# A change to a kernel

A Trainium2 kernel in Tile. Each change is traced through the code before it is run; then its result is given, and at the end why.

## The inputs

From the reference program:

~~~python
D_MODEL = 1024
BATCH = 1
SEQ = 256
DEPTH = 2
GRID_W = 64
ROPE_THETA = 10000.0
Q_BLOCK = 128
EPS = 1e-6
GQA_HEADS = 8
GQA_KV_HEADS = 2
GQA_GROUP = GQA_HEADS // GQA_KV_HEADS
GQA_HEAD_DIM = D_MODEL // 16
GQA_Q_W = GQA_HEADS * GQA_HEAD_DIM
GQA_KV_W = GQA_KV_HEADS * GQA_HEAD_DIM
MLA_HEADS = 8
MLA_NOPE_DIM = D_MODEL // 16
MLA_ROPE_DIM = D_MODEL // 32
MLA_V_DIM = D_MODEL // 16
MLA_QK_DIM = MLA_NOPE_DIM + MLA_ROPE_DIM
MLA_Q_RANK = (3 * D_MODEL) // 8
MLA_KV_RANK = D_MODEL // 4
MLA_OUT_W = MLA_HEADS * MLA_V_DIM
D_FF = 4 * D_MODEL
SPLIT_SIZES = (GQA_Q_W, GQA_KV_W, GQA_KV_W, MLA_Q_RANK, MLA_KV_RANK, MLA_ROPE_DIM, 2 * D_MODEL)
IN_W = sum(SPLIT_SIZES)
SPLIT_POINTS = [int(v) for v in np.cumsum(SPLIT_SIZES)[:-1]]
CHUNK = 64
RET_HEADS = 4
RET_DK = 64
RET_DV = 64
RET_THETA = 10000.0
DIFF_HEADS = 4
DIFF_DK = 64
DIFF_DV = 2 * DIFF_DK
ROPE_THETA_2 = 500000.0
ROPE_DIMS = DIFF_DK // 4
GLA_HEADS = 4
GLA_DK = 32
GLA_DV = 64
GLA_RANK = 16
N_GROUPS = 8
def setup_inputs(seed=0):
    out = dict(first_inputs(seed))
    for name, value in second_inputs(seed + 1).items():
        if name != "x":
            out[name + "_2"] = value
    return out
def setup_inputs(seed=0):
    import zlib
    import numpy as np
    out = dict(_drawn_inputs(seed))
    spreads = {}
    factors = {'b_mod_2': 2.992,
     'norm1_g_2': 8.0,
     'norm2_g_2': 5.113,
     'ret_norm_g_2': 8.0,
     'diff_q_g_2': 8.0,
     'diff_k_g_2': 8.0,
     'lam_q1_2': 8.0,
     'lam_k1_2': 8.0,
     'lam_q2_2': 8.0,
     'lam_k2_2': 8.0,
     'diff_sub_g_2': 8.0,
     'gla_w_a2_2': 3.653,
     'gla_b_a_2': 8.0,
     'gla_norm_g_2': 8.0,
     'router_b_2': 3.259}
    for name, (base, spread) in spreads.items():
        noise = np.random.default_rng([zlib.crc32(name.encode()), seed]).standard_normal(out[name].shape)
        drawn = base * np.exp(spread * noise) if base else spread * noise
        out[name] = jnp.asarray(drawn.astype(out[name].dtype))
    for name, factor in factors.items():
        out[name] = (out[name] * factor).astype(out[name].dtype)
    return out
~~~

## The kernel

This version passes the check below. Parts that the changes do not touch are left out, as marked.

~~~python
import math
from contextlib import ExitStack
import numpy as np
import concourse.bass as bass
import concourse.tile as tile
from concourse import mybir
from concourse._compat import with_exitstack
F = mybir.dt.float32
R = mybir.dt.float32r
BF = mybir.dt.bfloat16
I32 = mybir.dt.int32
U8 = mybir.dt.uint8
AF = mybir.ActivationFunctionType
OP = mybir.AluOpType
AX = mybir.AxisListType
PSUM = bass.MemoryType.PSUM
S, D, DEPTH, DFF = 256, 1024, 2, 4096
# ... lines 18 to 38 left out
def _rope_axial(dim):
# ... lines 40 to 48 left out
    sg = np.ones(dim, np.float32)
# ... lines 50 to 53 left out
def constants():
    b, b2 = Blob(), Blob()
    i = np.arange(128)
    b.add("ident", np.eye(128))
    b.add("ones", np.ones((128, 128)))
# ... lines 59 to 80 left out
        same = (i[:, None] // blk) == (i[None, :] // blk)
# ... lines 82 to 92 left out
    b.add("iota1", np.ones((128, 1)) * np.arange(1, 129)[None, :])
    b.add("gdesc", np.ones((128, 1)) * (8 - np.arange(8))[None, :])
    b.add("tri4", np.ones((128, 1)) * (np.arange(4)[None, :] < np.arange(4)[:, None]).reshape(1, 16))
    b.add("eidx", np.ones((128, 1)) * np.arange(32)[None, :])
    b.add("invf", np.ones((128, 1)) * _f32(INV_RET + INV_DIFF)[None, :])
    m8 = _f32(np.stack(masks, 1)).reshape(128, -1)
    return np.concatenate(b.parts, 1), np.concatenate(b2.parts, 1), m8, b.cols, b2.cols
VEC = [("pre_mix_g", 8), ("post_mix_g", 8), ("pre_ffn_g", 8), ("post_ffn_g", 8), ("q_a_norm_g", 3),
       ("kv_a_norm_g", 2), ("b_gate", 16), ("norm1_g_2", 8), ("b_mod_2", 48),
# ... lines 102 to 116 left out
def build(ctx, tc, I, out, cols, cols2, dbg=None):
# ... lines 118 to 120 left out
    cst = ctx.enter_context(tc.tile_pool(name="cst", bufs=1))
    big = ctx.enter_context(tc.tile_pool(name="big", bufs=1))
    wk = ctx.enter_context(tc.tile_pool(name="wk", bufs=1))
    ps = ctx.enter_context(tc.tile_pool(name="ps", bufs=1, space=PSUM))
    ctx.enter_context(tc.manual_schedule())
    def bank():
        return ps.tile([128, 512], F, name="bank", tag="bank", bufs=8)
    def mm(o, a, b, start, stop=False):
        pe.matmul(o, a, b, start=start, stop=stop, skip_group_check=True)
    def warm(n):
        p = bank()
        for _ in range(n):
            mm(p[:, :128], ident, ident, True, True)
    def small(w, dt=F, name="sm"):
        return wk.tile([128, w], dt, name=name, tag="sm%d" % w, bufs=6)
    def t2(shape=(128, 512), dt=F, name="t2"):
        return wk.tile(list(shape), dt, name=name, tag="t2", bufs=NT2)
# ... lines 138 to 143 left out
    tiles, when = {}, {}
    def add(name, src, k, n, split=None):
# ... lines 146 to 148 left out
    def pump():
        while st["issued"] < len(stream) and st["live"] + max(st["work"], st["reserve"]) < NSLOT:
            name, src, k, n, split = stream[st["issued"]]
            t = big.tile([128, k, n], F, name="w_" + name, tag="slot", bufs=NSLOT)
            if split == "turns":
                both.append((t, src))
                if len(both) == 2:
                    for ks, c in [(slice(a, a + TK), slice(0, n)) for a in range(0, k, TK)] if k == 8 else [
                            (slice(0, k), slice(0, 512)), *[(slice(a, a + KQ), slice(512, n)) for a in range(0, k, KQ)]]:
# ... lines 158 to 171 left out
    def slot(name, shape, dt=F):
        st["work"] += 1
        assert st["live"] + st["work"] <= NSLOT, (name, st)
        return big.tile(shape, dt, name=name, tag="slot", bufs=NSLOT)
# ... lines 176 to 202 left out
    def ahead(limit):
        while gst["next"] < min(limit, len(grans)):
# ... lines 205 to 209 left out
            hi = wk.tile([128, 512], R, name="wh", tag="wh", bufs=NSPLIT)
            lo = wk.tile([128, 512], R, name="wl", tag="wl", bufs=NSPLIT)
            act.activation(hi[:, :n], src, AF.Copy)
            gt[gst["next"]] = (hi, lo)
            low.append((lo[:, :n], src, hi[:, :n].bitcast(F), gst["next"]))
# ... lines 215 to 222 left out
    def gran(name, kk, c0):
        i = gst["use"]
        assert grans[i][:3] == (name, kk, c0), (grans[i], name, kk, c0)
        ahead(i + NSPLIT)
# ... lines 227 to 243 left out
    def tok_part(name, kk, c0, c1, ah, al, k, outs, start, stop):
        wh, wl = gran(name, kk, c0)
        n = c1 - c0
        for t in range(2):
            mm3(outs[t], ah[:, k, t * 128:(t + 1) * 128], al[:, k, t * 128:(t + 1) * 128],
                wh[:, :n], wl[:, :n], start, stop)
    def chan_part(name, kk, c0, c1, bh, bl, k, banks, start, stop):
        wh, wl = gran(name, kk, c0)
        for c in range((c1 - c0) // 128):
            o = banks[c // 2][:, (c % 2) * 256:(c % 2) * 256 + 256]
            s = start and c % 2 == 0
            sl = slice(c * 128, (c + 1) * 128)
            mm(o, wh[:, sl], bh[:, k], s)
            mm(o, wh[:, sl], bl[:, k], False)
            mm(o, wl[:, sl], bh[:, k], False, stop)
    x = cst.tile([128, 2, D], F, name="x")
    for t in range(2):
        nc.sync.dma_start(x[:, t], I["x"][t * 128:(t + 1) * 128, :])
    C = cst.tile([128, I["cst"].shape[1]], F, name="C")
    act.dma_start(C[:, :128], I["cst"][:, :128])
# ... lines 264 to 270 left out
    ident, ones, tri = K("ident"), K("ones"), K("tri")
    mhalf = cst.tile([128, 20], F, name="mhalf")
    pool.memset(mhalf, -0.5)
    vec = [cst.tile([128, NVEC], F, name="vec%d" % l) for l in range(DEPTH)]
    rows = cst.tile([128, DEPTH, NROW], F, name="rows")
    cact = cst.tile([128, 8], F, name="cact")
    def load_vec(l):
        raw = t2((128, 128), name="raw")
        pool.memset(raw, 0.0)
        for nm, w in VEC:
            o = VOFF[nm]
            if w == 1:
                for h in range(2):
                    nc.sync.dma_start(raw[o:o + 1, h * 64:h * 64 + 64], I[nm][l:l + 1, :])
                continue
            nc.sync.dma_start(raw[o:o + w, :], I[nm][l:l + 1, :].rearrange("o (r c) -> (o r) c", c=128))
        return raw
    def put_vec(l, raw):
        p = bank()
        mm(p[:, :128], raw, ident, True, True)
        dve.tensor_copy(vec[l], p[:, :NVEC])
    def load_rows():
        for nm, w in ROWS:
            o = ROFF[nm][0]
            src = I[nm]
            nc.sync.dma_start(rows[:, :, o:o + w], bass.AP(tensor=src.tensor, offset=src.offset, ap=[[0, 128], [w, DEPTH], [1, w]]))
    def load_col(ap):
        raw = wk.tile([8, 128], F, name="rcol", tag="dg", bufs=6)
        nc.sync.dma_start(raw, ap.rearrange("o (r c) -> (o r) c", c=128))
        return raw
    def put_col(raw):
        p = bank()
        mm(p[:, :8], raw, ident[:8, :8], True, True)
# ... lines 304 to 315 stand in the diff
        p = bank()
        mm(p[:, :8], crow, ident[:8, :8], True, True)
        cth = small(8)
        act.activation(cth, p[:, :8], AF.Tanh, scale=0.5)
        dve.scalar_tensor_tensor(cact, cth, 1.0, p[:, :8], op0=OP.add, op1=OP.mult)
        dve.tensor_scalar(cact, cact, 0.5, None, op0=OP.mult)
    def V(l, nm):
        o = VOFF[nm]
        return vec[l][:, o:o + dict(VEC)[nm]]
    def RW(l, nm):
        o, w = ROFF[nm]
        return rows[:, l, o:o + w]
    def sumsq(dst, src, on_act):
        junk = wk.tile([128, 512], BF, name="junk", tag="junk", bufs=1)
# ... lines 330 to 350 left out
    def diag(col, eng=None):
        d = wk.tile([128, 128], F, name="dg", tag="dg", bufs=6)
        (eng or dve).tensor_scalar(d, ident, col, None, op0=OP.mult)
        return d
    def to_pair(hi, lo, src, scale=None):
        if scale is None:
            act.activation(hi, src, AF.Copy)
            dve.tensor_tensor(lo, src, hi.bitcast(F), op=OP.subtract)
        else:
            act.activation(hi, src, AF.Copy, scale=scale)
            dve.scalar_tensor_tensor(lo, src, scale, hi.bitcast(F), op0=OP.mult, op1=OP.subtract)
# ... lines 362 to 364 left out
    def norm_steps(src, dg, n, hi, lo, A, B=None):
        for k0 in range(0, n, 2):
            p = bank()
            for k in range(k0, min(n, k0 + 2)):
                for t in range(2):
                    o = (k - k0) * 256 + t * 128
                    if dg is None:
                        pe.transpose(p[:, o:o + 128], src(t, k), ident)
# ... lines 373 to 375 left out
            for k in range(k0, min(n, k0 + 2)):
                s = p[:, (k - k0) * 256:(k - k0) * 256 + 256]
                if B is None:
                    to_pair(hi[:, k], lo[:, k], s, A[:, k:k + 1])
                    continue
                h = t2((128, 256), name="h")
                hs.append((k, h))
                if k % 2:
                    act.activation(h, s, AF.Identity, scale=A[:, k:k + 1], bias=B[:, k:k + 1])
                else:
                    dve.tensor_scalar(h, s, A[:, k:k + 1], B[:, k:k + 1], op0=OP.mult, op1=OP.add)
            for k, h in hs:
                act.activation(hi[:, k], h, AF.Copy)
                (pool if k % 2 else dve).tensor_tensor(lo[:, k], h, hi[:, k].bitcast(F), op=OP.subtract)
            yield
    def x_stats(steps=False):
        ss = small(4)
        def quarter(h, t):
            sumsq(ss[:, h * 2 + t:h * 2 + t + 1], x[:, t, h * 512:(h + 1) * 512], True)
        def total():
            s2 = small(2)
            pool.tensor_tensor(s2, ss[:, 0:2], ss[:, 2:4], op=OP.add)
            return rstd(s2, D)
        parts = [lambda h=h, t=t: quarter(h, t) for h in range(2) for t in range(2)]
# ... lines 400 to 403 left out
        return total()
    def x_chunk(t, k):
        return x[:, t, k * 128:(k + 1) * 128]
    def x_hat(dst):
        r = x_stats()
        ahead(gst["use"] + NSPLIT)
        for h in range(2):
            for t in range(2):
                sl = slice(h * 512, (h + 1) * 512)
                if t:
                    dve.tensor_scalar(dst[:, t, sl], x[:, t, sl], r[:, t:t + 1], None, op0=OP.mult)
# ... lines 415 to 422 stand in the diff
            mm(p[:, t * 128:(t + 1) * 128], ones, diag(r[:, t:t + 1], pool), True, True)
        row = wk.tile([128, 256], F, name="trow", tag="brow", bufs=1)
        dve.tensor_copy(row, p[:, :256])
        return row
    def bcast_row(col):
        r = wk.tile([128, D], F, name="brow", tag="brow", bufs=1)
        for h in range(2):
            p = bank()
            for k in range(4):
                mm(p[:, k * 128:(k + 1) * 128],
                   col[:, h * 4 + k:h * 4 + k + 1].to_broadcast([128, 128]), ident, True, True)
            if h:
                act.activation(r[:, 512:], p, AF.Copy)
# ... lines 436 to 438 left out
    class Post:
        def __init__(self, acc, gain):
            self.acc, self.gain = acc, gain
            self.ss, self.ag = small(4), {}
        def half(self, h):
            for t in range(2):
                sumsq(self.ss[:, h * 2 + t:h * 2 + t + 1], self.acc[t][h], True)
            for t in range(2):
                self.ag[h, t] = t2(name="ag")
                dve.tensor_tensor(self.ag[h, t], self.acc[t][h], self.gain[:, h * 512:(h + 1) * 512], op=OP.mult)
        def add(self, sq=None):
# ... lines 450 to 453 left out
            r = rstd(s2, D)
            if sq is not None:
                pool.tensor_tensor(r, r, sq[0], op=OP.mult)
            for h in range(2):
                for t in range(2):
                    sl = slice(h * 512, (h + 1) * 512)
                    dve.scalar_tensor_tensor(x[:, t, sl], self.ag[h, t], r[:, t:t + 1], x[:, t, sl], op0=OP.mult, op1=OP.add)
    def next_norm(steps, n=2):
        for _ in range(n):
            next(steps)
        def before(k):
            if 1 <= k <= 4 - n:
                next(steps)
        return before
    modc = [cst.tile([128, 48], F, name="modc%d" % l) for l in range(DEPTH)]
    mod_q, mod_late = [], []
    def mod_tail(keep=0):
# ... lines 471 to 483 stand in the diff
    def mod_ops():
        while True:
            if not mod_q or gst["use"] < when.get("mod%d_%d" % mod_q[0], 1 << 30) + DELAY:
                if side and st["ffn"]:
                    next(side[0], None)
                yield
                continue
            l, s = mod_q.pop(0)
            nm = "mod%d_%d" % (l, s)
            w = tiles[nm]
            mod_tail(NACC - 1)
            acc = wk.tile([128, 512], F, name="macc", tag="macc", bufs=NACC)
            dve.tensor_scalar(acc, w[:, 0], cact[:, 0:1], None, op0=OP.mult)
            yield
            for k in range(1, 8):
                dve.scalar_tensor_tensor(acc, w[:, k], cact[:, k:k + 1], acc, op0=OP.mult, op1=OP.add)
                if k == 7:
                    done(nm)
                    mod_late.append((l, s, acc))
# ... lines 503 to 514 left out
    NACC = 2
# ... lines 516 to 520 left out
    ms = iter(range(12 * DEPTH))
    def m():
        j, s = divmod(next(ms), 12)
        add("mod%d_%d" % (j, s), kp(I["w_mod_2"][j])[:, :, s * 512:(s + 1) * 512], 8, 512)
        mod_q.append((j, s))
    def stream_first(l):
        w = kp(I["w_in"][l])
# ... lines 528 to 531 left out
        add("kvup%d" % l, kp(I["w_kv_up"][l]), 2, 1024, full(2, 1024))
        add("qup%d" % l, kp(I["w_q_up"][l]), 3, 768, full(3, 768, 384))
# ... lines 534 to 538 left out
        add("ba%d" % l, kp(I["w_branch_a"][l]), 4, 1024, half)
        m()
        add("bb%d" % l, kp(I["w_branch_b"][l]), 4, 1024, half)
        for h in range(2):
            add("wo%d_%d" % (l, h), kp(I["w_o"][l])[:, :, h * 512:(h + 1) * 512], 8, 512, full(8, 512))
        up, dn = kp(I["w_ffn_up"][l]), kp(I["w_ffn_down"][l])
# ... lines 545 to 566 left out
    def attention(n, qk, heads_of, pair, vsrc, fill):
        Sb, PD, PT, full_, PS, cnt = {}, {}, {}, [], {}, {}
        for i in range(n + 4):
            if i < n:
                Sb[i] = qk(i)
            for h in full_:
                s = t2((128, 2, 256), name="PTs")
                src = PT.pop(h).rearrange("p (k q) -> p k q", k=2)
                if (h + h // 4) % 2:
                    act.activation(s, src, AF.Copy)
# ... lines 577 to 580 left out
            ahead(gst["use"] + NSPLIT)
# ... lines 582 to 595 left out
            if not 0 <= u < n:
                continue
# ... lines 598 to 608 left out
    def first_layer(l):
# ... lines 610 to 614 left out
        rx = []
# ... lines 616 to 618 left out
        before = next_norm(norm_steps(x_chunk, None, 8, uh, ul, V(l, "pre_mix_g") if l else put_col(st["first"])), 2 if l else 1)
        if l == 0:
            act.dma_start(C[:, 128:], I["cst"][:, 128:])
# ... lines 622 to 631 left out
        for i, a, b in IN_TILES:
# ... lines 633 to 635 left out
            for k in range(8):
                if i == 1:
                    before(k)
                    if k == 2:
                        later(*stats[:-1], lambda: rx.append(stats[-1]()))
                tok_part("in%d_%d" % (l, i), k, 0, b - a, uh, ul, k, [q[:, :b - a] for q in o], k == 0, k == 7)
                if i == 0 and k == 2 and l == 0:
                    for j in range(DEPTH):
# ... lines 644 to 651 left out
            for t in range(2):
                act.activation(Z[:, t, a:b], o[t][:, :b - a], AF.Copy, scale=rx[0][:, t:t + 1])
            if i == 2:
                rbc = row_of(rx[0])
# ... lines 656 to 710 left out
        for t in range(2):
            for h in range(2):
                kv = ok[t][h].rearrange("p (h e) -> p h e", e=128)
                act.activation(kb4[:, t, h * 4:h * 4 + 4, 0:64], kv[:, :, 0:64], AF.Copy, scale=r4[:, 2 + t:3 + t])
                act.activation(vb4[:, t, h * 4:h * 4 + 4, :], kv[:, :, 64:128], AF.Copy, scale=r4[:, 2 + t:3 + t])
# ... lines 716 to 721 left out
        for t in range(2):
            for h in range(2):
                act.activation(qb[:, t, h * 384:(h + 1) * 384], oq[t][h][:, :384], AF.Copy, scale=r4[:, t:t + 1])
        free(1)
        ra = t2((128, 2, 8, 32), name="ra")
# ... lines 727 to 735 left out
        for (o, i_) in ((0, 8), (8, 0)):
            for t in range(2):
                v = lambda a, z: a[:, t].rearrange("p h (w e) -> p h w e", w=2)[:, :, :, z:z + 8]
                sn = sinB[:, t, :].rearrange("p (w e) -> p w e", w=2)[:, :, o:o + 8]
                pool.tensor_tensor(v(ra, o), v(qb4[:, :, :, 64:96], i_), sn[:, None].to_broadcast([128, 8, 2, 8]), op=OP.mult)
        pool.tensor_tensor(qb4[:, :, :, 64:96], qb4[:, :, :, 64:96], cosB[:, :, None, :].to_broadcast([128, 2, 8, 32]), op=OP.mult)
        pool.tensor_tensor(qb4[:, :, :, 64:96], qb4[:, :, :, 64:96], ra, op=OP.add)
        G = slot("G", [128, 16, 256])
# ... lines 744 to 748 left out
        def gate(g):
# ... lines 750 to 760 left out
            def turned(b):
                for c in range(2):
                    j = g * 4 + b * 2 + c
                    act.activation(G[:, j], tg[b][:, c], AF.Tanh, scale=0.5, bias=hb[:, j:j + 1])
# ... lines 765 to 778 left out
        for t in range(2):
            p = bank()
            for a in range(4):
                pe.transpose(p[:, a * 128:(a + 1) * 128], sq[:, t, 2 * a:2 * a + 2, :], ident)
            act.activation(qT[:, :, t * 128:(t + 1) * 128], p.rearrange("p (a q) -> p a q", a=4), AF.Copy, scale=0.125)
        p = bank()
        for t in range(2):
            pe.transpose(p[:, t * 128:(t + 1) * 128], sq[:, t, 8:10, :], ident)
# ... lines 787 to 795 left out
        def lat_t(h):
            p = bank()
            for t in range(2):
                pe.transpose(p[:96, t * 128:(t + 1) * 128], qb4[:, t, h, :], ident)
                pe.transpose(p[:96, 256 + t * 128:256 + (t + 1) * 128], kb4[:, t, h, :], ident)
            A2[h] = t2((128, 2, 256), name="A2")
            src = p[:96, :].rearrange("p (a q) -> p a q", a=2)
            if h % 2:
                act.activation(A2[h][:96], src, AF.Copy)
# ... lines 805 to 859 left out
        for g in range(2):
# ... lines 861 to 864 left out
            def merge(o, c):
                tb = t2((128, 2, 256), name="tb")
                hi, lo = MG[:, 0, c:c + 2], MG[:, 1, c:c + 2]
                def low():
                    dve.scalar_tensor_tensor(lo, tb, 0.5, hi.bitcast(F), op0=OP.mult, op1=OP.subtract)
                return [lambda: dve.scalar_tensor_tensor(tb, G[:, 8 + c:10 + c], 1.0, o, op0=OP.add, op1=OP.mult),
                        lambda: pool.tensor_tensor(tb, TA[:, c:c + 2], tb, op=OP.add),
                        lambda: act.activation(hi, tb, AF.Copy, scale=0.5), low]
# ... lines 873 to 878 left out
        acc = [[None, None], [None, None]]
        post = Post(acc, gain)
        for h in range(2):
            for t in range(2):
                acc[t][h] = bank()
            for k in range(8):
# ... lines 885 to 889 left out
                tok_part("wo%d_%d" % (l, h), k, 0, 512, MG[:, 0], MG[:, 1], k, [acc[0][h], acc[1][h]], k == 0, k == 7)
# ... lines 891 to 901 left out
        before = next_norm(norm_steps(x_chunk, None, 8, uh, ul, V(l, "pre_ffn_g")))
        H = slot("H", [128, 2, 2, 4, 256], R)
        def up(j):
# ... lines 905 to 911 left out
            def evac(b):
                hh = t2(name="hh")
                hi, lo = (H[:, j % 2, q, b * 2:b * 2 + 2] for q in range(2))
                return [lambda: act.activation(hh, o[b], AF.Relu), lambda: act.activation(hh, hh, AF.Square),
                        lambda: act.activation(hi, hh, AF.Copy),
                        lambda: dve.tensor_tensor(lo, hh, hi.bitcast(F), op=OP.subtract)]
# ... lines 918 to 929 left out
        acc = [[bank() for _ in range(2)] for _ in range(2)]
        post = Post(acc, gain)
        for j in range(8):
# ... lines 933 to 938 left out
            for k, h in ([(k, h) for h in range(2) for k in range(4)] if j == 7 else [(k, h) for k in range(4) for h in range(2)]):
                tok_part("dn%d_%d" % (l, j), k, h * 512, h * 512 + 512, H[:, j % 2, 0], H[:, j % 2, 1], k,
                         [acc[0][h], acc[1][h]], j == 0 and k == 0, j == 7 and k == 3)
                if j == 7 and h and k == 0:
                    post.half(0)
            done("dn%d_%d" % (l, j))
        free(2)
        post.half(1)
        post.add(rsq)
        mod_tail()
        dump("xf%d" % l, x)
    C2W = I["cst2"].shape[1]
    router = cst.tile([128, 8, NE], F, name="router")
    rbias = cst.tile([128, NE], F, name="rbias")
    wa2 = cst.tile([16, 2, 128], F, name="wa2")
# ... lines 954 to 960 stand in the diff
    NF = 40
    BD_DVE = (0, 1, 3, 5)
    cosR, sinR = cst.tile([128, 2, 64], F, name="cosR"), cst.tile([128, 2, 64], F, name="sinR")
    cosD, sinD = cst.tile([128, 2, 16], F, name="cosD"), cst.tile([128, 2, 16], F, name="sinD")
    neglam = [cst.tile([128, 1], F, name="neglam%d" % l) for l in range(DEPTH)]
    gsub = [cst.tile([128, 128], F, name="gsub%d" % l) for l in range(DEPTH)]
    def tables():
        MAGIC = 12582912.0
        tp = 2.0 * math.pi
        p1 = math.floor(tp * 2 ** 9) / 2 ** 9
        p2 = math.floor((tp - p1) * 2 ** 21) / 2 ** 21
# ... lines 972 to 1010 left out
        for l in range(DEPTH):
# ... lines 1012 to 1023 left out
    def stream_second(l):
        w = kp(I["w_in_2"][l])
# ... lines 1026 to 1029 left out
        for h in range(2):
            add("out%d_%d" % (l, h), kp(I["w_out_2"][l])[:, :, h * 512:(h + 1) * 512], 8, 512, "out")
        for i in range(NE // 2):
            for nm, src, k, n in (("g", I["w_gate_2"], 8, 512), ("u", I["w_up_2"], 8, 512), ("d", I["w_down_2"], 4, 1024)):
# ... lines 1034 to 1048 left out
                dve.tensor_tensor(dest.rearrange("p t (g e) -> p t g e", e=e), y.rearrange("p (t g) e -> p t g e", t=2), gate, op=OP.mult)
        return [squares, norm, gated]
    def silu_gate(src, gain, dest):
        th = t2((128, 512), name="th")
        def second():
            dve.scalar_tensor_tensor(th, th, 1.0, src, op0=OP.add, op1=OP.mult)
            pool.tensor_tensor(dest.rearrange("p (g e) -> p g e", e=64), th.rearrange("p (g e) -> p g e", e=64),
                               gain[:, None, :].to_broadcast([128, 8, 64]), op=OP.mult)
        return [lambda: act.activation(th, src, AF.Tanh, scale=0.5), second]
    def second_mix(l):
        reserve(6)
# ... lines 1060 to 1065 stand in the diff
            return c2[:, a:b]
        decay = K2("decay").rearrange("p (h t) -> p h t", h=4)
        GB = slot("GB", [128, 4096])
        gq, gk = GB[:, 0:256], GB[:, 256:512]
        gv = GB[:, 512:1024].rearrange("p (t e) -> p t e", t=2)
        gr = GB[:, 1024:1536]
        qbd = GB[:, 1536:2560].rearrange("p (t h q) -> p t h q", t=2, h=4)
        Am = GB[:, 2560:4096].rearrange("p (t h q) -> p t h q", t=3, h=4)
        act.dma_start(GB[:, 2560:2560 + 896], I["m8"])
        DA = slot("DA", [128, 4096])
        QK = DA[:, 0:2048].rearrange("p (s t e) -> p s t e", s=2, t=2)
# ... lines 1077 to 1079 left out
        dve.scalar_tensor_tensor(a1, ms(1), 1.0, V(l, "norm1_g_2"), op0=OP.add, op1=OP.mult)
        HT = slot("HT", [128, 2, 8, 256], R)
        hh, hl = HT[:, 0], HT[:, 1]
        before = next_norm(norm_steps(x_hat(DA[:, :2048].rearrange("p (t e) -> p t e", t=2)), None, 8, hh, hl, a1, ms(0)))
        oa, ob = bank(), bank()
        for k in range(8):
            before(k)
            wh, wl = gran("H%d" % l, k, 0)
            mm(oa[:, :256], wh[:, 0:128], hh[:, k], k == 0)
            mm(oa[:, :256], wh[:, 0:128], hl[:, k], False)
            mm(oa[:, :256], wl[:, 0:128], hh[:, k], False, k == 7)
            for t in range(2):
# ... lines 1092 to 1097 stand in the diff
        act.activation(gr, ob, AF.Copy)
        rg_ = c2[:, C2W + 1760:].rearrange("p (s c t e) -> p s c t e", s=2, c=2, t=2)
        gcol = [small(1), small(1)]
        for s_, nm in enumerate(("diff_q_g_2", "diff_k_g_2")):
            g16 = RW(l, nm)
            pool.tensor_tensor(rg_[:, s_, 0], cosD, g16[:, None, 0:16].to_broadcast([128, 2, 16]), op=OP.mult)
            for a, b in ((0, 8), (8, 0)):
                pool.tensor_tensor(rg_[:, s_, 1, :, a:a + 8], sinD[:, :, a:a + 8], g16[:, None, b:b + 8].to_broadcast([128, 2, 8]), op=OP.mult)
            pool.tensor_scalar(gcol[s_], V(l, nm), 1.0, K2("norot"), op0=OP.subtract, op1=OP.mult)
            pool.tensor_scalar(gcol[s_], gcol[s_], 1.0, 1.0 if s_ else 0.125, op0=OP.add, op1=OP.mult)
        pool.tensor_copy(m8, GB[:, 2560:2560 + 896].rearrange("p (v s) -> p v s", v=7))
        oa, ob = bank(), bank()
        for k in range(8):
            wh, wl = gran("G%d" % l, k, 0)
            for c in range(2):
                o = oa[:, c * 256:(c + 1) * 256]
                sl = slice(c * 128, (c + 1) * 128)
                mm(o, wh[:, sl], hh[:, k], k == 0 and c == 0)
                mm(o, wh[:, sl], hl[:, k], False)
                mm(o, wl[:, sl], hh[:, k], False, k == 7)
            for t in range(2):
                q = slice(t * 128, (t + 1) * 128)
                mm3(ob[:, t * 256:(t + 1) * 256], hh[:, k, q], hl[:, k, q], wh[:, 256:512], wl[:, 256:512], k == 0 and t == 0, k == 7)
        done("G%d" % l)
        ahead(gst["use"] + 2)
        act.activation(gq, oa[:, 0:256], AF.Copy, scale=32 ** -0.5)
        dve.tensor_copy(gk, oa[:, 256:512])
        act.activation(GB[:, 512:1024], ob, AF.Copy)
# ... lines 1126 to 1133 left out
        act.activation(ab, ab, AF.Exp, scale=-1.0)
# ... lines 1135 to 1142 left out
        for t in range(2):
            tk = slice(t * 128, (t + 1) * 128)
# ... lines 1145 to 1149 left out
        sgate = wk.tile([128, 2, 512], F, name="sgate", tag="brow", bufs=1)
# ... lines 1151 to 1193 left out
        def keys(t):
            nv = 8 - t
            tk = slice(t * 128, (t + 1) * 128)
# ... lines 1197 to 1199 left out
        def r1(o):
            rt = [wk.tile([128, 512], F, name="rt", tag="macc", bufs=NACC).rearrange("p (g e) -> p g e", e=64) for _ in range(2)]
# ... lines 1202 to 1213 left out
        def r2(o):
            rg = t2((128, 512), name="rg")
            def out_of(t):
                act.activation(rg[:, t * 256:(t + 1) * 256], o[t][:, 256:512], AF.Copy)
                dve.tensor_copy(rv[:, t], o[t][:, 0:256])
            return [lambda: out_of(0), lambda: out_of(1)] + silu_gate(rg, RW(l, "ret_norm_g_2"), sgate[:, 0])
        def d3(o):
            return [lambda: act.activation(dv[:, 0], o[0], AF.Copy), lambda: dve.tensor_copy(dv[:, 1], o[1])]
# ... lines 1222 to 1230 left out
        def to_mt(k0):
            p = bank()
            for k in (k0, k0 + 1):
                for t in range(2):
                    pe.transpose(p[:, (k - k0) * 256 + t * 128:(k - k0) * 256 + t * 128 + 128], mixed[:, t, k * 128:(k + 1) * 128], ident)
# ... lines 1236 to 1255 left out
        for i, (t, v) in enumerate(steps):
            tk = slice(t * 128, (t + 1) * 128)
            if v == 0:
                p = bank()
                mm(p, gk[:, tk], qbd[:, t].rearrange("p h q -> p (h q)"), True, True)
                act.activation(Am[:, t], p.rearrange("p (h q) -> p h q", h=4), AF.Copy)
# ... lines 1262 to 1267 left out
            else:
                act.activation(Am[:, 2], p4, AF.Copy)
# ... lines 1270 to 1274 left out
        for t in range(2):
            for h in range(4):
                oo = o[:, t * 256 + h * 64:t * 256 + h * 64 + 64]
                e = slice(h * 64, (h + 1) * 64)
# ... lines 1279 to 1287 left out
        for t in range(2):
            p, q = bank(), bank()
            for h in range(4):
                hs = slice(h * 128, (h + 1) * 128)
                pe.transpose(p[:, hs], QK[:, 0, t, hs], ident)
                pe.transpose(q[:, hs], QK[:, 1, t, hs], ident)
            tk = slice(t * 128, (t + 1) * 128)
            act.activation(dqT[:, :, tk], p.rearrange("p (h q) -> p h q", h=4), AF.Copy, scale=gcol[0])
            q4 = q.rearrange("p (h q) -> p h q", h=4)
            dve.tensor_scalar(kbd[0:64, :, 0, tk], q4[0:64], gcol[1][0:64], None, op0=OP.mult)
            act.activation(kbd[64:128, :, 1, tk], q4[64:128], AF.Copy, scale=gcol[1][64:128])
# ... lines 1299 to 1303 left out
        def ret_t(t):
            rt = hold["rt"]
            p = bank()
            for a in range(4):
                pe.transpose(p[:, a * 128:(a + 1) * 128], rt[t][:, 2 * a:2 * a + 2, :].rearrange("p g e -> p (g e)"), ident)
            tk = slice(t * 128, (t + 1) * 128)
            p4 = p.rearrange("p (a q) -> p a q", a=4)
            dve.tensor_copy(rqbd[0:64, :, 0, tk], p4[0:64, 0:2])
            act.activation(rqbd[64:128, :, 1, tk], p4[64:128, 0:2], AF.Copy)
            act.activation(rkT[:, :, tk], p4[:, 2:4], AF.Copy)
# ... lines 1314 to 1347 left out
        for i in range(nu + 4):
# ... lines 1349 to 1351 left out
            if turned is not None:
                a = t2((128, 3, 128), name="aT")
                src = AT.pop(h)[:, :384].rearrange("p (b q) -> p b q", b=3)
                (act.activation(a, src, AF.Copy) if h % 2 else dve.tensor_copy(a, src))
# ... lines 1356 to 1367 left out
            if a is not None:
                if h % 2 == 0:
                    oD.append(bank())
                for tt in range(2):
                    od = oD[0][:, tt * 256 + h % 2 * 128:tt * 256 + h % 2 * 128 + 128]
                    hs = slice(h * 128, (h + 1) * 128)
# ... lines 1374 to 1378 left out
            if not 3 <= i < nu + 3:
                continue
# ... lines 1381 to 1399 left out
        for a in range(2):
            w0, w1 = Ws[a]
            for j in range(2):
                h = 2 * a + j
                e = slice(h * 64, (h + 1) * 64)
                for t in range(2):
                    oo = o[:, t * 256 + h * 64:t * 256 + h * 64 + 64]
                    mm(oo, w0[:, j, t * 128:(t + 1) * 128], rv[:, 0, e], True, t == 0)
                    if t:
                        mm(oo, w1[:, j], rv[:, 1, e], False, True)
        n2 = head_norm(o, 8, 64, sgate[:, 0], mixed[:, :, 0:256])
        later(lambda: (n1[1](), n2[0]()), lambda: (n1[2](), n2[1]()), n2[2])
        out_part(1, OUT_ORDER[0])
        out_part(0, OUT_ORDER[1])
        drain()
        dump("mixed%d" % l, mixed)
        free(2)
        to_mt(4)
# ... lines 1418 to 1426 stand in the diff
        out_part(1, OUT_ORDER[2])
        for h in range(2):
            out_part(h, OUT_ORDER[3])
            done("out%d_%d" % (l, h))
            sl = slice(h * 512, (h + 1) * 512)
            for t in range(2):
                tmp = t2(name="pn")
                dve.tensor_tensor(tmp, out_o[h][t], g1[:, sl], op=OP.mult)
                (dve if h else pool).tensor_tensor(x[:, t, sl], x[:, t, sl], tmp, op=OP.add)
        free(2)
        dump("xm%d" % l, x)
    route_ahead = {}
    def list_past(cnt, pl3, wg3, nblk_i, eid_i, ov):
# ... lines 1440 to 1445 left out
        dve.tensor_tensor_scan(run_, e2, ones[:, :32], 0.0, op0=OP.add, op1=OP.mult)
        dve.tensor_copy(nblk_i, run_[:, 31:32])
        dve.tensor_tensor(run_, run_, e2, op=OP.subtract)
        idx = K("iota1")[:, :NBLK][:, :, None].to_broadcast([128, NBLK, NE])
        o = [t2((128, NBLK, NE), name="o%d" % j) for j in range(3)]
        for j in range(3):
            dve.scalar_tensor_tensor(ss[j], run_, j + 1.0, ss[j], op0=OP.add, op1=OP.mult)
            dve.tensor_tensor(o[j], ss[j][:, None, :].to_broadcast([128, NBLK, NE]), idx, op=OP.is_equal)
# ... lines 1454 to 1465 left out
            for j, src in enumerate((pl3, wg3)):
                dve.tensor_tensor(o2, o1, src[:, t][:, None, :].to_broadcast([128, NBLK, NE]), op=OP.mult)
                dve.tensor_reduce(ov[:, j, t], o2, axis=AX.X, op=OP.add)
            dve.tensor_tensor(ov[:, 0, t], ov[:, 0, t], bs, op=OP.subtract)
    def second_moe(l):
        ms = lambda i: modc[l][:, i * 8:i * 8 + 8]
        a2, b2, ra = route_ahead[l]
        xT = [t2((128, 2, 256), name="xT") for _ in range(4)]
        steps = x_stats(True)
        def turn(k0, on_act):
            p = bank()
# ... lines 1477 to 1483 stand in the diff
            else:
                dve.tensor_copy(xT[k0 // 2], v)
        steps[0]()
        steps[1]()
        turn(0, True)
        turn(2, True)
        p = bank()
        for k in range(8):
            mm(p[:, :NE], b2[:, k:k + 1].to_broadcast([128, 128]), router[:, k], k == 0, k == 7)
        rb = small(32, name="rb")
        dve.tensor_copy(rb, p[:, :NE])
        steps[2]()
        steps[3]()
# ... lines 1497 to 1502 stand in the diff
        for k in range(8):
            c = (k % 4) * 32
            mm(p[c:c + 32, :256], ra[:, k], xT[k // 2][:, k % 2], k < 4, k >= 4)
        lg = t2((128, 256), name="lg")
        dve.tensor_copy(lg, p[:, :256])
        p = bank()
        for t in range(2):
            mm(p[:, t * 32:(t + 1) * 32], lg[:, t * 128:(t + 1) * 128], sumI, t == 0, True)
        warm(WARM)
        B64 = lambda nm: wk.tile([128, 64], F, name=nm, tag="rt64", bufs=8)
        sc, bi = B64("sc"), B64("bi")
        th = B64("th")
        for t in range(2):
            dve.scalar_tensor_tensor(th[:, t * 32:(t + 1) * 32], p[:, t * 32:(t + 1) * 32], rx[:, t:t + 1], rb, op0=OP.mult, op1=OP.add)
        act.activation(th, th, AF.Tanh, scale=0.5)
# ... lines 1518 to 1530 left out
        dve.tensor_tensor(v3(gs), v3(gs), gs_m[:, :, None].to_broadcast([128, 2, NG]), op=OP.is_equal)
        dve.tensor_tensor(v3(gs), v3(gs), K("gdesc")[:, None, :].to_broadcast([128, 2, NG]), op=OP.mult)
        dve.tensor_reduce(gs_m, v3(gs), axis=AX.X, op=OP.max)
        dve.tensor_tensor(v3(gs), v3(gs), gs_m[:, :, None].to_broadcast([128, 2, NG]), op=OP.is_equal)
# ... lines 1535 to 1545 left out
        dve.tensor_tensor(q4(eqm), vj, vi, op=OP.is_equal)
# ... lines 1547 to 1562 left out
        mm(p[:, 32:64], ones, sel[:, 0:32], False, True)
# ... lines 1564 to 1566 left out
        mm(p[:, 0:32], ones, sel[:, 0:32], True)
        mm(p[:, 0:32], ones, sel[:, 32:64], False, True)
        act.activation(cnt, p[:, 0:32], AF.Copy)
        dump("wgt%d" % l, wgt)
        dump("plc%d" % l, plc)
        iota1 = K("iota1")
        pl3, wg3 = w3(plc), w3(wgt)
        nblk_i = wk.tile([128, 1], I32, name="nblk_i", tag="nblk", bufs=1)
        eid_i = wk.tile([128, NBLK], I32, name="eid_i", tag="eidi", bufs=1)
        ov = wk.tile([128, 2, 2, NBLK], F, name="ov", tag="ov", bufs=1)
        def hot(i):
            A = slice(2 * i, 2 * i + 2)
            oh, og = t2((128, 2, 2, 64), name="oh"), t2((128, 2, 2, 64), name="ohg")
            dve.tensor_tensor(oh, iota1[:, :64][:, None, None, :].to_broadcast([128, 2, 2, 64]),
# ... lines 1581 to 1591 stand in the diff
                h_ = quarter("wh").rearrange("p (k s) -> p k s", k=4)
                hg += [h_[:, k] for k in range(4)]
# ... lines 1594 to 1600 stand in the diff
                        dve.tensor_scalar(hg[k], o, a2[:, k:k + 1], b2[:, k:k + 1], op0=OP.mult, op1=OP.add)
                    else:
                        act.activation(hg[k], o, AF.Identity, scale=a2[:, k:k + 1], bias=b2[:, k:k + 1])
                if k0 == 0 and between is not None:
                    between()
            p = bank()
            for t in range(2):
                pe.transpose(p[:, t * 128:(t + 1) * 128], oh[:, t], ident)
            for t in range(2):
                mm(p[:, 256:257], og[:, t], ones[:, 0:1], t == 0, t == 1)
            oT, gp = t2((128, 2, 128), R, name="oT"), small(1)
            act.activation(oT, p[:, :256].rearrange("p (t q) -> p t q", t=2), AF.Copy)
            dve.tensor_copy(gp, p[:, 256:257])
            return hg, (oT, gp)
        def evac_y(py, gp, last=False):
            y = [(quarter("wl", R), quarter("wl", R)) for _ in range(2)]
# ... lines 1617 to 1624 left out
        acc = []
        def combine(i, oT, y):
            if not acc:
                acc.extend([bank(), bank()] for _ in range(2))
            for h in range(2):
                sl = slice(h * 512, (h + 1) * 512)
                for t in range(2):
                    c = acc[t][h] if i < NE // 2 - 1 else bank()
                    mm(c, oT[:, t], y[h][0], i in (0, NE // 2 - 1))
                    mm(c, oT[:, t], y[h][1], False)
                    if i < NE // 2 - 1:
                        continue
                    dve.tensor_tensor(x[:, t, sl], x[:, t, sl], c, op=OP.add)
                    if l == DEPTH - 1:
                        (act if t else nc.sync).dma_start(out[t * 128:(t + 1) * 128, sl], x[:, t, sl])
        def past_places():
            OV = [slot("OV", [128, 2, 2048]) for _ in range(2)]
            nblk = nc.values_load(nblk_i[0:1, 0:1], min_val=0, max_val=NBLK - 1)
            with tc.For_i(0, nblk, 1) as iv:
                e = nc.sync.value_load(eid_i[0:1, bass.ds(iv, 1)], min_val=0, max_val=NE - 1)
                cur = wk.tile([128, 2, 2], F, name="cur", tag="cur", bufs=1)
# ... lines 1646 to 1661 stand in the diff
                        dve.tensor_scalar(hg[:, k], o, a2[:, k:k + 1], b2[:, k:k + 1], op0=OP.mult, op1=OP.add)
                    else:
                        act.activation(hg[:, k], o, AF.Identity, scale=a2[:, k:k + 1], bias=b2[:, k:k + 1])
                p = bank()
                for t in range(2):
                    pe.transpose(p[:, t * 128:(t + 1) * 128], og[:, t].rearrange("p j s -> p (j s)"), ident)
                oT = t2((128, 2, 128), name="oT")
                act.activation(oT, p[:, :256].rearrange("p (t q) -> p t q", t=2), AF.Copy)
                cnt_ = [0]
                def half(src, j, k, n):
                    b = OV[cnt_[0] % 4 // 2][:, cnt_[0] % 2].rearrange("p (k n) -> p k n", n=n)
# ... lines 1673 to 1677 left out
                for src, o in ((I["w_gate_2"], pg), (I["w_up_2"], pu)):
                    for j in range(2):
                        b = half(src, j, 4, 512)
                        for k in (0, 2):
                            mm(o[0:64], hg[:, j * 4 + k], b[:, k], j == 0 and k == 0, j == 1 and k == 2)
                            mm(o[64:128], hg[:, j * 4 + k + 1], b[:, k + 1], j == 0 and k == 0, j == 1 and k == 2)
                gs_, us_ = t2(name="gs_"), t2(name="us_")
                act.activation(gs_, pg, AF.Copy)
# ... lines 1686 to 1694 left out
                for j in range(2):
                    b = half(I["w_down_2"], j, 2, 1024)
# ... lines 1697 to 1699 left out
                y = quarter("wl")
                act.activation(y[0:64], py[0][0:64], AF.Copy)
                dve.tensor_copy(y[64:128], py[1][64:128])
                for h in range(2):
                    for t in range(2):
                        mm(acc[t][h], oT[h * 64:(h + 1) * 64, t], y[h * 64:(h + 1) * 64], False)
            reserve(0)
            free(2)
        h2, oT = place(*hot(0))
        pend = None
        for i in range(NE // 2):
            ea, eb = 2 * i, 2 * i + 1
            last = i == NE // 2 - 1
            def two(nm, n, lhs, outs):
                ta, tb_ = tiles["e%s%d_%d" % (nm, l, ea)], tiles["e%s%d_%d" % (nm, l, eb)]
                order = [(k, hf) for k in range(n) for hf in range(len(outs))]
                for k, hf in sorted(order, key=lambda v: v[1]) if last else order:
                    c, o = slice(hf * 512, (hf + 1) * 512), outs[hf]
# ... lines 1718 to 1727 left out
            if i == 0:
                list_past(cnt, pl3, wg3, nblk_i, eid_i, ov)
                g2_ = bcast_row(ms(5))
# ... lines 1731 to 1734 left out
            if last:
                for t in range(2):
                    for h in range(2):
                        sl = slice(h * 512, (h + 1) * 512)
                        tmp = t2(name="pn")
                        dve.tensor_tensor(tmp, acc[t][h], g2_[:, sl], op=OP.mult)
# ... lines 1741 to 1744 left out
            for a in (0, 256) if last else (0,):
                sl = slice(a, a + 256 if last else 512)
                dve.tensor_tensor(u_[:, sl], sg[:, sl], pu[:, sl], op=OP.mult)
            def turn_u(n=1):
                for a in range(0, 4, 4 // n):
                    b = a + 4 // n
                    p = bank()
                    for k in range(a, b):
                        pe.transpose(p[:, k * 128:(k + 1) * 128], u_[:, k * 128:(k + 1) * 128] if last else u_[:, k::4], ident)
# ... lines 1754 to 1756 left out
                    else:
                        act.activation(uT[:, a:b], v, AF.Copy)
# ... lines 1759 to 1761 left out
            else:
                nxt = place(*spots, turn_u)
# ... lines 1764 to 1773 left out
    for l in range(DEPTH):
        stream_first(l)
    for l in range(DEPTH):
        stream_second(l)
    plan()
    st["first"] = load_col(I["pre_mix_g"][0:1, :])
    reserve(5)
    raw = [load_vec(l) for l in range(DEPTH)]
# ... lines 1782 to 1787 left out
    for l in range(DEPTH):
# ... lines 1789 to 1799 left out
NSPLIT = 4
_INS = ["x", "w_in", "b_gate", "q_norm_g", "k_norm_g", "q_a_norm_g", "kv_a_norm_g", "w_q_up", "w_kv_up",
        "w_branch_a", "w_branch_b", "w_o", "w_ffn_up", "w_ffn_down", "pre_mix_g", "post_mix_g", "pre_ffn_g",
        "post_ffn_g", "c_2", "positions_2", "w_mod_2", "b_mod_2", "norm1_g_2", "norm2_g_2", "w_in_2",
# ... lines 1804 to 1806 left out
def kernel(**inputs):
# ... lines 1808 to 1812 left out
    given.update(cst=c1, cst2=c2, m8=m8)
    arrays, aps = {}, {}
    for name, a in given.items():
        arrays["in_" + name] = a
        aps[name] = nc.dram_tensor("in_" + name, a.shape, mybir.dt.from_np(a.dtype), kind="ExternalInput").ap()
    aps["x"] = aps["x"][0]
    out = nc.dram_tensor("out_0", (1, S, D), F, kind="ExternalOutput").ap()
# ... lines 1820 to 1823 left out
~~~

## The check

Each version is built for the chip and then run in the instruction-level simulator with its race detector on. The run must end, and the outputs must be finite and agree with the reference within bounds. A version can fail by a data race, a semaphore race, a deadlock, NaN or inf, wrong values, a read of memory that it has not written, or a refusal by the build. The simulator fills memory that was never written with NaN and refuses most reads of bytes that still belong to an earlier tile. Tile gives a tile its slot at its first write; tiles of one tag take their slots in the order in which the code first writes them, while other ready work may be reordered; a deadlock over slots is found when the kernel is built.

## Change 1, to the kernel above

~~~diff
--- before.py
+++ after.py
@@ -304,12 +304,15 @@
         col = small(8)
         dve.tensor_copy(col, p[:, :8])
         return col
-    moe_vec = cst.tile([128, DEPTH, 3, 8], F, name="moe_vec")
-    def load_moe_vec():
+    g2run = cst.tile([128, DEPTH, 8], F, name="g2run")
+    modr = cst.tile([128, DEPTH, 2, 8], F, name="modr")
+    turned_ = nc.dram_tensor("mod_turned", (DEPTH, 2, D), F, kind="Internal").ap()
+    def turn_mod(back):
         for l in range(DEPTH):
-            nc.sync.dma_start(moe_vec[:, l, 0], I["norm2_g_2"][l].rearrange("(p k) -> p k", p=128))
-            for i in range(2):
-                nc.sync.dma_start(moe_vec[:, l, 1 + i], I["b_mod_2"][l, (3 + i) * D:(4 + i) * D].rearrange("(p k) -> p k", p=128))
+            if back:
+                act.dma_start(modr[:, l], turned_[l].rearrange("s (p k) -> p s k", p=128))
+            else:
+                act.dma_start(turned_[l].rearrange("s (k p) -> p s k", p=128), modc[l][:, 24:40].rearrange("p (s k) -> p s k", s=2))
     def load_c():
         return load_col(I["c_2"])
     def put_c(crow):
@@ -415,8 +418,6 @@
                 else:
                     act.activation(dst[:, t, sl], x[:, t, sl], AF.Copy, scale=r[:, t:t + 1])
         return lambda t, k: dst[:, t, k * 128:(k + 1) * 128]
-    def x_run(t, k):
-        return x[:, t, k::8]
     def row_of(r):
         p = bank()
         for t in range(2):
@@ -471,13 +472,6 @@
         while len(mod_late) > keep:
             l, s, acc = mod_late.pop(0)
             p = bank()
-            if s in (6, 7, 8, 9):
-                h = slice((s % 2) * 64, (s % 2) * 64 + 64)
-                for k in range(8):
-                    mm(p[h, k:k + 1], acc[:, k::8], ones[:, 0:1], True, True)
-                j = s // 2
-                dve.tensor_tensor(modc[l][h, j * 8:j * 8 + 8], p[h, :8], moe_vec[h, l, j - 2], op=OP.add)
-                continue
             for c in range(4):
                 mm(p[:, c:c + 1], acc[:, c * 128:(c + 1) * 128], ones[:, 0:1], True, True)
             dve.tensor_tensor(modc[l][:, s * 4:s * 4 + 4], p[:, :4], V(l, "b_mod_2")[:, s * 4:s * 4 + 4], op=OP.add)
@@ -954,7 +948,7 @@
     pos_i = cst.tile([128, 2], I32, name="pos_i")
     def load_second():
         nc.sync.dma_start(router, rows_of(I["router_w_2"]))
-        load_moe_vec()
+        nc.sync.dma_start(g2run, I["norm2_g_2"].rearrange("l (p k) -> p l k", p=128))
         nc.sync.dma_start(rbias, I["router_b_2"][None, :].to_broadcast([128, NE]))
         nc.sync.dma_start(wa2, I["gla_w_a2_2"].rearrange("l r c -> r l c"))
         nc.sync.dma_start(pos_i, I["positions_2"].rearrange("o (t p) -> p (o t)", p=128))
@@ -1060,6 +1054,8 @@
         ms = lambda i: modc[l][:, i * 8:i * 8 + 8]
         c2 = slot("c2", [128, C2W + 224 + 1536 + 128])
         act.dma_start(c2[:, :C2W], I["cst2"])
+        if l == 0:
+            turn_mod(False)
         m8 = c2[:, C2W:C2W + 224].bitcast(U8)[:, :7 * 128].rearrange("p (v s) -> p v s", v=7)
         def K2(name):
             a, b = cols2[name]
@@ -1092,6 +1088,8 @@
                 q = slice(t * 128, (t + 1) * 128)
                 mm3(ob[:, t * 256:(t + 1) * 256], hh[:, k, q], hl[:, k, q], wh[:, 16:272], wl[:, 16:272], k == 0 and t == 0, k == 7)
         done("H%d" % l)
+        if l == 0:
+            turn_mod(True)
         ahead(gst["use"] + 2)
         gaT = t2((16, 256), name="gaT")
         dve.tensor_copy(gaT, oa[:16, :256])
@@ -1418,9 +1416,9 @@
         g1 = bcast_row(ms(2))
         a2 = small(8, name="a2")
         ra = t2((128, 8, NE), name="ra")
-        dve.scalar_tensor_tensor(a2, ms(4), 1.0, moe_vec[:, l, 0], op0=OP.add, op1=OP.mult)
+        dve.scalar_tensor_tensor(a2, modr[:, l, 1], 1.0, g2run[:, l], op0=OP.add, op1=OP.mult)
         pool.tensor_tensor(ra, router, a2[:, :, None].to_broadcast([128, 8, NE]), op=OP.mult)
-        route_ahead[l] = (a2, ms(3), ra)
+        route_ahead[l] = (a2, modr[:, l, 0], ra)
         out_part(1, OUT_ORDER[1])
         to_mt(0)
         out_part(0, OUT_ORDER[2])
@@ -1477,7 +1475,7 @@
             for k in (k0, k0 + 1):
                 for t in range(2):
                     o = (k - k0) * 256 + t * 128
-                    pe.transpose(p[:, o:o + 128], x_run(t, k), ident)
+                    pe.transpose(p[:, o:o + 128], x[:, t, k::8], ident)
             v = p.rearrange("p (k q) -> p k q", k=2)
             if on_act:
                 act.activation(xT[k0 // 2], v, AF.Copy)
@@ -1497,6 +1495,10 @@
         rx = steps[4]()
         turn(4, False)
         turn(6, True)
+        xr = [[wk.tile([128, 4, 128], F, name="xr", tag=("macc", "wh")[h], bufs=(NACC, NSPLIT)[h]) for h in range(2)] for t in range(2)]
+        for h in range(2):
+            for t in range(2):
+                act.activation(xr[t][h], x[:, t].rearrange("p (c k) -> p k c", k=8)[:, h * 4:h * 4 + 4], AF.Copy, scale=rx[:, t:t + 1])
         def quarter(tag, dt=F):
             return wk.tile([128, 512], dt, name="q" + tag, tag=tag, bufs=NSPLIT)
         p = bank()
@@ -1581,11 +1583,8 @@
                               pl3[:, :, A][:, :, :, None].to_broadcast([128, 2, 2, 64]), op=OP.is_equal)
             pool.tensor_tensor(og, oh, wg3[:, :, A][:, :, :, None].to_broadcast([128, 2, 2, 64]), op=OP.mult)
             oh, og = [z.rearrange("p t e s -> p t (e s)") for z in (oh, og)]
-            on = t2((128, 2, 128), name="on")
-            act.activation(on[:, 0], oh[:, 0], AF.Copy, scale=rx[:, 0:1])
-            dve.tensor_scalar(on[:, 1], oh[:, 1], rx[:, 1:2], None, op0=OP.mult)
-            return on, oh, og
-        def place(on, oh, og, between=None):
+            return oh, og
+        def place(oh, og, between=None):
             hg = []
             for k0 in (0, 4):
                 p = bank()
@@ -1594,7 +1593,7 @@
                 for k in range(k0, k0 + 4):
                     o = p[:, (k - k0) * 128:(k - k0 + 1) * 128]
                     for t in range(2):
-                        mm(o, x_run(t, k), on[:, t], t == 0, t == 1)
+                        mm(o, xr[t][k // 4][:, k % 4], oh[:, t], t == 0, t == 1)
                 for k in range(k0, k0 + 4):
                     o = p[:, (k - k0) * 128:(k - k0 + 1) * 128]
                     if k % 2:
@@ -1646,16 +1645,16 @@
                 dve.tensor_copy(cur, ov[:, :, :, bass.ds(iv, 1)].rearrange("p j t o -> p j (t o)"))
                 oh, og = t2((128, 2, 64), name="oh"), t2((128, 2, 2, 64), name="ohg")
                 for t in range(2):
-                    dve.tensor_scalar(oh[:, t], iota1[:, :64], cur[:, 0, t:t + 1], rx[:, t:t + 1], op0=OP.is_equal, op1=OP.mult)
+                    dve.tensor_scalar(oh[:, t], iota1[:, :64], cur[:, 0, t:t + 1], None, op0=OP.is_equal)
                     dve.tensor_scalar(og[:, t], iota1[:, :64][:, None, :].to_broadcast([128, 2, 64]), cur[:, 0, t:t + 1],
                                       cur[:, 1, t:t + 1], op0=OP.is_equal, op1=OP.mult)
                 two_i = t2((128, 64), name="two_i")
                 dve.tensor_tensor(two_i, ident[:, 0:64], ident[:, 64:128], op=OP.add)
                 p = bank()
-                hg = quarter("wh").rearrange("p (k s) -> p k s", k=8)
+                hg = t2((128, 8, 64), name="hgp")
                 for k in range(8):
                     for t in range(2):
-                        mm(p[:, k * 64:(k + 1) * 64], x_run(t, k), oh[:, t], t == 0, t == 1)
+                        mm(p[:, k * 64:(k + 1) * 64], xr[t][k // 4][:, k % 4], oh[:, t], t == 0, t == 1)
                 for k in range(8):
                     o = p[:, k * 64:(k + 1) * 64]
                     if k % 2:
~~~

### Trace

1. Inventory, in diff order.
   - `moe_vec` [128,2,3,8] leaves pool `cst`. `g2run` [128,2,8], `modr` [128,2,2,8] and DRAM `mod_turned` (2,2,1024) arrive, with `turn_mod`.
   - `x_run` is removed, and the branch of `mod_tail` for chunks 6 to 9 is removed.
   - `load_second` loads `g2run` in place of `moe_vec`.
   - `second_mix(0)` calls `turn_mod(False)` near its start and `turn_mod(True)` after `done("H%d" % l)`.
   - `a2` and `route_ahead` read `modr` and `g2run`.
   - The transposes of `turn` read `x[:, t, k::8]` directly.
   - `second_moe` adds four `xr` tiles: two of tag "macc", two of tag "wh".
   - `hot` drops `on`, `place` takes two arguments, and the matmuls read `xr`.
   - `past_places` drops the `rx` factor, takes `hg` from tag "t2" and reads `xr`.

2. Space in `cst`. `moe_vec` took 2·3·8·4 = 192 bytes per partition. `g2run` takes 64 and `modr` 128, also 192. Each `xr` tile holds 4·128 = 512 fp32, the width of `acc` ("macc") and of "wh" tiles, so no tag grows. `hgp` is 8·64 = 512 fp32, the default "t2" size. Nothing grows.

3. Chunks 6 to 9 in the plain path. For s=6 the write is `modc[l][:, 24:28]`, for s=9 it is `[:, 36:40]`. Column 24+c at partition p holds modulation feature (24+c)·128+p. The bias `V(l, "b_mod_2")[:, s * 4:s * 4 + 4]` is a slice of 48 columns with the same layout. The four one-column matmuls have start True and disjoint columns. A later start clears bits in the bank, not data, as the Trainium skill's PSUM page states, and nothing accumulates afterwards. This closes.

4. The turn through DRAM, by index. Columns 24:40 become s in 0..1 and k in 0..7. The destination `"s (k p) -> p s k"` puts partition p, column (s,k) at s·1024 + k·128 + p. For p=5, s=1, k=2 that is 1024+261, feature 261 of modulation vector 4. The return `"s (p k) -> p s k"` reads s·1024 + 8p + k, so `modr[p, l, s, k]` holds feature 8p+k. That matches `x[:, t, k::8]`, where chunk k at partition p is feature 8p+k. `g2run` holds `norm2_g_2[l, 8p+k]`. s=0 was `ms(3)` and s=1 was `ms(4)`; `a2` uses `modr[:, l, 1]` and the shift uses `modr[:, l, 0]`. The values agree.

5. Are these DMAs legal? On the way out the DRAM side has steps 1, 1024 and 128. Since 1024 = 8·128, s and k merge into one dimension of 16 at step 128, with one element per run. The source columns are 16 contiguous. That is 2048 elements per layer, 128 per engine over 16 engines, far below 65,535. `pos_i` already loads with a last step of 128. The return has three dimensions on the DRAM side: 8 by 128, 1024 by 2, 1 by 8, with contiguous runs of 8. In SBUF, partitions come from dim 0 on both sides. Slow descriptors, but legal.

6. Does the read of `turned_` wait for the write? Both are issued by `act`. The DMA page of the Trainium skill says two DMAs on one queue are not ordered and that the reader must wait for the first DMA's completion semaphore. No explicit wait is printed. Tile records RAW dependencies for each instruction and generates the semaphores. The open point is that `turned_` comes from `nc.dram_tensor(...)` and not from a tile pool. No printed line shows that such a tensor is exempt from the access history, and no line outside tracking orders the pair. Should it be exempt, the result would be a race on DRAM. The doubt remains as a risk and is not a finding.

7. Is `modc[1]` complete when `turn_mod(False)` runs in `second_mix(0)`? `stream_first` places the `m()` calls, 24 chunks in all by `range(12 * DEPTH)`, and all first layers are streamed before the second layers. `mod_tail()` at the end of `first_layer` empties `mod_late`. The only other printed call is `mod_tail(NACC - 1)`, which keeps one chunk, so the last chunk of layer 1 has to be flushed by that end call. The loop that drives the layers is left out. `r1` also takes both "macc" slots in `second_mix`, which fits modulation having ended. Chunks 6 to 9 are not the last of their layer. The printed lines support completion.

8. First writers of the small tiles. `g2run` is written in `load_second`, which already loads `router`, read in the same place. `modr` is written for both layers in `second_mix(0)` after H, and is read at `a2` far below and again in `second_mix(1)`. This closes.

9. `xr` values. `x[:, t].rearrange("p (c k) -> p k c", k=8)[:, h * 4:h * 4 + 4]` gives shape [128,4,128], element (kk,c) being feature 8c+4h+kk. `xr[t][k // 4][:, k % 4]` is therefore feature 8c+k, scaled by `rx[:, t:t + 1]`, which is read from `rx = steps[4]()` just above. For k=0, k=5 and k=7 the pairs (0,0), (1,1), (1,3) hold. The one-hot now carries 1 instead of `rx`, so the product is the same. In `past_places` the scale also leaves `oh`, so it is applied once. Operands remain fp32 in SBUF on both sides of the matmul. `x` changes only in the last `combine`, so the snapshot equals what was read before.

10. Slots of "wh". Four exist. `xr` holds two through the last reader. `place` takes two more, one per `k0`. Trip 0: 2+2 = 4. Trip 1: the `quarter("wh")` for k0=0 needs a slot from `hg` of trip 0, last read by the gate and up matmuls. Those precede `dve.tensor_tensor(u_[:, sl], sg[:, sl], pu[:, sl], op=OP.mult)`, which precedes `nxt = place(*spots, turn_u)`. PE reaches them with no need of the new tile. Middle trips repeat this. The last trip calls no `place`. Would a slot held by `xr` be demanded by rotation? Slots come from a free pool, so the two released ones serve. In `past_places` a fifth tile would have been stuck beside a prepared `hg`; `hg = t2((128, 8, 64), name="hgp")` avoids that.

11. Slots of "macc". Two exist and both go to `xr[0][0]` and `xr[1][0]`. Earlier holders are modulation accumulators and `rt`, whose readers come before the MoE. In layer 1 `rt` waits for the last `place` or `past_places` of layer 0, which is earlier work. No cycle. The granules of `ahead` for the next layer could hold "wh", but `x_hat` starts them after the MoE; the cutoff lines in `ahead` are left out.

12. Slots of "t2". `on` disappears per `hot`, and `hgp` adds one inside the loop of `past_places`. `NT2` is left out, so the exact peak cannot be formed. `hgp` is released after the gate and up matmuls, and nothing shown waits on it in a circle.

13. Arity and leftovers. `hot` returns two values and `place(oh, og, between=None)` takes them in both calls. No printed use of `moe_vec`, `x_run` or `on` survives. `tensor_scalar(..., None, op0=OP.is_equal)` follows an accepted form.

14. Weighing. No certain fault was met. The riskiest access is the DRAM read-back in `turn_mod(True)`, ordered by Tile's RAW tracking; after it comes the shared "wh" tag, closed by the up matmuls ahead of `place`. The forecast is a pass, with a race on `mod_turned` as the leading alternative and a slot deadlock next.

Verdict before the run: it passes the check (chance of passing: 72 in 100).

### Result

The version passed the check. It also gave the right result on a Trainium2 chip.

## Why change 1 passed

A near version deadlocked:

~~~text
DeadlockException: Deadlock detected!
Tile qwh_11398 (needed by I-11366, BassTileLoopBlock from kernel.py::1642) is waiting for a slot of tag 'wh' of pool 'wk' (bufs=4); all of that tag's slots are held by qwh_11270, qwh_11290, xr_10096, xr_10098.
If the tiles on a line above must be live at the same time, raise bufs= for their tag or give some of them another tag.
  line 1819, in kernel: with tile.TileContext(nc) as tc:
~~~

From that version to this one:

~~~diff
--- before.py
+++ after.py
@@ -1652,5 +1652,5 @@
                 dve.tensor_tensor(two_i, ident[:, 0:64], ident[:, 64:128], op=OP.add)
                 p = bank()
-                hg = quarter("wh").rearrange("p (k s) -> p k s", k=8)
+                hg = t2((128, 8, 64), name="hgp")
                 for k in range(8):
                     for t in range(2):
~~~

The tightest place is tag "wh" of pool `wk`, which the message gives as bufs=4. The change adds two long-lived holders: `xr[t][1]`, written before `hot` and still read by `xr[t][k // 4][:, k % 4]` in both `place` and `past_places`. Each `place` takes two more through `quarter("wh")`, one per `k0`, so the tag is exactly full while a prepared `hg` waits for its gate and up matmuls.

`past_places` then needs its own `hg`. In the near version that line is `hg = quarter("wh")...`, a fifth live tile. The message shows it: `qwh_11398`, needed by the loop block, waits while `qwh_11270`, `qwh_11290`, `xr_10096` and `xr_10098` hold all four slots. The two `qwh` holders are likely the `hg` tiles of a `place` whose readers come after the loop block, which is scheduled as one unit.

Here `hg = t2((128, 8, 64), name="hgp")` moves that tile to tag "t2", the only line that differs, and the build finds slots. The old kernel could use "wh" there because its matmuls read `x_run`, straight from `x`, so no `xr` tile held a "wh" slot. The rule, that a tag's live tiles cannot exceed its bufs, comes from the message.

The trace in hindsight. The forecast was right. Step 10 decided it: it counted two `xr` plus two `place` tiles against four and foresaw that a fifth in `past_places` "would have been stuck beside a prepared `hg`", exactly the near version's message. One sentence of step 9 goes too far: that `x` changes only in the last `combine`. The sums held in `acc` are multiplied by `g2_` into `tmp` in the last trip before that `combine`, which adds only its own fresh banks, so they must reach `x` by lines left out. Its conclusion holds, because the printed readers of `xr`, in `place` and `past_places`, come before that point. Step 6 left the ordering of the DRAM round trip through `turned_` open; the run with the race detector reported nothing there, and the chip result was right. Step 12 could not total tag "t2" because `NT2` is left out; the pass shows it suffices. Step 7 relied partly on the unprinted layer loop for `modc[1]` being complete, and step 11 left the cutoff in `ahead` open; the correct result agrees with both.

To carry over. When a change parks long-lived tiles in an existing tag, count that tag's live tiles at every other user, including a loop block scheduled as one unit between a tile's write and its readers, and compare with bufs.
